# A change to a kernel

A Trainium2 kernel in Tile. Each change is traced through the code before it is run; then its result is given, and at the end why.

## The inputs

From the reference program:

~~~python
D_MODEL = 1024
BATCH = 1
SEQ = 256
DEPTH = 2
GRID_W = 64
CTX_LEN = 256
MLA_HEADS = 8
Q_LORA = 256
KV_LORA = 128
NOPE_DIM = 64
ROPE_DIM = 32
V_DIM = 64
ROPE_THETA = 10000.0
Q_BLOCK = 128
SSD_HEADS = 8
SSD_HEAD_DIM = 64
SSD_INNER = SSD_HEADS * SSD_HEAD_DIM
SSD_GROUPS = 2
SSD_STATE = 64
CONV_W = 5
CHUNK = 128
MLA_COLS = Q_LORA + KV_LORA + ROPE_DIM
XBC_DIM = SSD_INNER + 2 * SSD_GROUPS * SSD_STATE
SSD_COLS = SSD_INNER + XBC_DIM + 2 * SSD_HEADS
IN_COLS = MLA_COLS + SSD_COLS
MIX_WIDTH = MLA_HEADS * V_DIM + SSD_INNER
N_GROUPS = 4
EXPERTS_PER_GROUP = 8
N_EXPERTS = N_GROUPS * EXPERTS_PER_GROUP
TOP_K_INNER = 2
EXPERT_FF = 256
EPS = 1e-6
kernel_name = "hybrid_mla_ssd_hmoe_prefix_dit"
~~~

The reference program's inputs, by name, type and shape:

~~~text
x: float32 [1, 256, 1024]
c: float32 [1, 1024]
ctx: float32 [1, 256, 1024]
c_ctx: float32 [1024]
w_mod: float32 [2, 1024, 6144]
b_mod: float32 [2, 6144]
norm1_g: float32 [2, 1024]
norm2_g: float32 [2, 1024]
w_in: float32 [2, 1024, 1712]
q_norm_g: float32 [2, 256]
w_qb: float32 [2, 256, 768]
kv_norm_g: float32 [2, 128]
w_kvb: float32 [2, 128, 1024]
conv_w: float32 [2, 5, 768]
conv_b: float32 [2, 768]
a_log: float32 [2, 2, 8]
dt_bias: float32 [2, 2, 8]
d_skip: float32 [2, 8]
ssd_norm_g: float32 [2, 512]
w_out: float32 [2, 1024, 1024]
router_w1: float32 [2, 1024, 4]
router_b1: float32 [2, 4]
router_w2: float32 [2, 1024, 32]
router_b2: float32 [2, 32]
w_gate: float32 [2, 32, 1024, 256]
w_up: float32 [2, 32, 1024, 256]
w_down: float32 [2, 32, 256, 1024]
final_g: float32 [1024]
~~~

## The kernel

This version passes the check below. Parts that the changes do not touch are left out, as marked.

~~~python
import concourse.bass as bass
import concourse.tile as tile
from concourse import mybir
F32 = mybir.dt.float32
F32R = mybir.dt.float32r
I32 = mybir.dt.int32
AF = mybir.ActivationFunctionType
ALU = mybir.AluOpType
AX = mybir.AxisListType
PSUM = bass.MemoryType.PSUM
DRAM = bass.MemoryType.DRAM
D = 1024
EPS = 1e-6
ATT_SCALE = 96.0 ** -0.5
NE = 32
CAPS = (64, 32)
RING = 1
WHB = 4
BIG_BUFS = 10
LOOK = 3
BIG = 1.0e30
LOAD_TAGS = ("RBBBBBBBBWWWWBB", "RBBBBBBWWWWBBBB")
RAW = ("RRRBRRR", "RBBRRRR")
H2M = "AVAV"
H2A = "GGGGVVVV"
LTG = ("GV", "GV")
WG = ("GV", "GV")
MG = ("GV", "GV")
XKEY = ("gu", 0, 0)
AHEAD = ((1, "B", 1, 0), (3, "B", 2, 0), (3, "B", 3, 0))
SMALL = ({2: 'ccxx', 3: 'pppq', 4: 'yyqj', 8: 'mmMM'}, {4: 'pppq', 7: 'yyqj', 6: 'MMlk', 10: 'saom', 12: 'ccxx', 16: 'XYUZ'})
EARLY = 5
QUARTER = {"c": ("cv", 2), "x": ("xw", 2), "p": ("p", 3), "t": ("pT", 2), "y": ("yt", 2), "j": ("jk", 1), "q": ("xp", 2),
           "b": ("bm", 2), "m": ("sml", 2), "M": ("M", 4), "h": ("hx", 1)}
MTAGS = ("pppt", "tyyx")
MSMALL = 5
MBULK = (1, 0, 1, 0, 1, 0, 1, 0, 1, 0, 0, 0, 0, 0)
WOB = ("WWWW", "WWWW")
FB = (99, 5)
BMK = 6
LATE = ((15, 16, 17), (16,))
PINM = (False, True)
AH = (3, 2)
LK = (0, 1, 3, 6)
WK = 5
GB = 0
OE = "VVVVGGGG"
PIN0 = True
HB = "GV"
TK = (-1, -1, -1, -1, 0, 1, 2, 3)
EADD = ("GGGGGGGG", "GGGG")
SPOS = (13, 12)
ET = mybir.EngineType
TAIL_ENG = {ET.PE, ET.DVE, ET.Activation, ET.Pool}
FIN_ENG = {ET.PE, ET.DVE, ET.Activation, ET.Pool}
ME = {ET.PE}
MODS = (((0, 1), (0, 2), (1, 0)), ((1, 1), (1, 2)))
ATT_W = (70.0, 45.0)
SSD_W = (28.0, 15.0)
MOD_W = (28.0, 18.0)
CPK = {}
_o = 0
for _n, _w in (("n1g", 16), ("qg", 4), ("kvg", 2), ("ssg", 8), ("cw", 60), ("cb", 12), ("bsh", 16), ("bsc", 16)):
    CPK[_n] = (_o, _w)
    _o += _w
CPK_W = _o
KC = {}
_o = 0
for _n, _w in (("ident", 128), ("sel", 2), ("iota", 128), ("rope", 512), ("ropc", 2),
               ("tok", 4), ("le", 128), ("ge", 128), ("kcos", 64), ("ksin", 64)):
    KC[_n] = (_o, _w)
    _o += _w
KC_W = _o
KC_A = KC["kcos"][0]
RPK_W = 152
def _tile_kernel(tc, A, out, dbg=None):
    nc = tc.nc
    pin = tc.keep_in_program_order
    V, S, G, T = nc.vector, nc.scalar, nc.gpsimd, nc.tensor
    from contextlib import ExitStack, nullcontext
    es = ExitStack()
    cp = es.enter_context(tc.tile_pool(name="const", bufs=1))
    P = es.enter_context(tc.tile_pool(name="main", bufs=1))
    psB = es.enter_context(tc.tile_pool(name="psB", bufs=2, space=PSUM))
    psC = es.enter_context(tc.tile_pool(name="psC", bufs=2, space=PSUM))
    psY = es.enter_context(tc.tile_pool(name="psY", bufs=1, space=PSUM))
    psT = es.enter_context(tc.tile_pool(name="psT", bufs=2, space=PSUM))
    psM = es.enter_context(tc.tile_pool(name="psM", bufs=1, space=PSUM))
    dp = es.enter_context(tc.tile_pool(name="dram", bufs=1, space=DRAM))
    def bk():
        return psB.tile([128, 512], F32, tag="bk", name="bk")
    def sc():
        return psC.tile([128, 512], F32, tag="sc", name="sc")
    def py_():
        return psY.tile([128, 512], F32, tag="py", name="py")
    def tp():
        return psT.tile([128, 512], F32, tag="tp", name="tp")
    def md_():
        return psM.tile([128, 512], F32, tag="md", name="md")
    def big(name, dt=F32):
        return P.tile([128, 2048], dt, tag="big", name=name, bufs=BIG_BUFS)
    def wh(name, dt=F32):
        return P.tile([128, 2048], dt, tag="wh", name=name, bufs=WHB)
    def ringt():
        return P.tile([128, 2048], F32, tag="ring", name="ring", bufs=RING)
    def tw(tag, bufs, name, dt=F32):
        return P.tile([128, 512], dt, tag=tag, name=name, bufs=bufs)
    def t4(name):
        return P.tile([128, D], F32, tag="t4", name=name, bufs=2)
    def sm(shape, tag, bufs=1, dt=F32):
        return P.tile(shape, dt, tag=tag, name=tag, bufs=bufs)
    pinned = [False]
    def rload(src, shape, t=None, after=None):
        n = 1
        for s in shape[1:]:
            n *= s
        v = (wh("wl") if t is None else t)[:, :n]
        if after is not None:
            V.tensor_copy(v[:, 0:1], after)
        d = nc.sync.dma_start(v, src)
        if pinned[0]:
            pin(d)
        if len(shape) == 3:
            v = v.rearrange("p (a b) -> p a b", a=shape[1])
        return v
    def dump(name, ap):
        if dbg is not None and name in dbg:
            nc.gpsimd.dma_start(dbg[name], ap)
    xs = cp.tile([128, 4, D], F32, name="xs")
    kc = cp.tile([128, KC_A + 256], F32, name="kc")
    kd = cp.tile([128, KC_W - KC_A + CPK_W + RPK_W + 128], F32, name="kd")
# ... lines 132 to 135 left out
    ke = cp.tile([128, 544], F32, name="ke")
    rw, ones, rM = ke[:, 0:288].rearrange("p (k e) -> p k e", k=8), ke[:, 288:416], ke[:, 416:544].rearrange("p (t e) -> p t e", t=4)
    cc = cp.tile([128, 8, 2], F32, name="cc")
    csT = kc[:, KC_A:KC_A + 256].rearrange("p (k m) -> p k m", k=8)
    mhalf = cp.tile([128, 8], F32, name="mhalf")
    rev = cp.tile([128, 32], F32, name="rev")
    revb = cp.tile([128, 4], F32, name="revb")
# ... lines 143 to 145 left out
    for t in range(4):
        nc.sync.dma_start(xs[:, t], A["xin"][t])
    V.memset(csT, 0.0)
    V.memset(mhalf, -0.5)
    V.memset(ones, 1.0)
    for g in range(4):
        G.memset(revb[:, g:g + 1], (4 - g) * BIG)
    def kcs(n):
        o, w = KC[n]
        return kd[:, o - KC_A:o - KC_A + w] if o >= KC_A else kc[:, o:o + w]
    def cps(n, l):
        o, w = CPK[n]
        return cpk[:, o + l * (w // 2):o + (l + 1) * (w // 2)]
    ident, le, ge, iota = kcs("ident"), kcs("le"), kcs("ge"), kcs("iota")
    rope = kcs("rope").rearrange("p (a t) -> p a t", a=2)
    ropc = kcs("ropc")
    rws = {}
    kcos = kcs("kcos").rearrange("p (a t) -> p a t", a=2)
    ksin = kcs("ksin").rearrange("p (a t) -> p a t", a=2)
    S.activation(csT[:, :, 0:2], cc, AF.Silu)
    def late_consts(after):
        V.tensor_copy(kc[:, 130:131], after)
        V.tensor_copy(rpk[:, 0, 0:1], after)
        rws[0] = rw
        V.tensor_copy(kd[:, 0:1], after)
        V.tensor_copy(rws[0][:, 0, 0:1], after)
        nc.sync.dma_start(kc[:, 130:KC_A], A["kc"][:, 130:KC_A])
        nc.sync.dma_start(kd[:, 0:kd_c], A["kc"][:, KC_A:])
        nc.sync.dma_start(rpk.rearrange("p l c -> p (l c)"), A["rpk"].to_broadcast([128, 152]))
        nc.sync.dma_start(rws[0], A["rw"][0])
    def rstd_of(ss, n, dim, r=None):
        if r is None:
            r = P.tile([128, 8], F32, tag="rstd", name="rstd", bufs=4)[:, :n]
        G.tensor_scalar(r, ss, 1.0 / dim, EPS, op0=ALU.mult, op1=ALU.add)
        G.tensor_tensor(r, r, mhalf[:, :n], op=ALU.pow)
        return r
    modd = {}
    modT = {}
    def mod_norm1(l, pre=()):
        a1 = cp.tile([128, 2, 8], F32, tag="a1", name="a1", bufs=2)
        b1 = cp.tile([128, 2, 8], F32, tag="b1", name="b1", bufs=2)
        modT[l, "a1"], modT[l, "b1"] = a1, b1
        for b in range(8):
            w = pre[b] if b < len(pre) else rload(A["wm0"][l, b], [128, 8, 256], big("wm") if pre else None)
            pm = md_()
            for k in range(8):
                g = k % 4
                T.matmul(pm[32 * g:32 * g + 32, 0:256], csT[:, k, :], w[:, k], start=(k < 4), stop=(k >= 4))
            mr = tw("bm", 2, "mr")[:, 0:256]
            V.tensor_copy(mr, pm[:, 0:256])
            yield 0.9
            pt = tp()
            for s in range(2):
                T.matmul(pt[:, 2 * s:2 * s + 2], mr[:, s * 128:(s + 1) * 128], kcs("sel"), start=True, stop=True)
            V.tensor_scalar(b1[:, :, b], pt[:, 0:2], cps("bsh", l)[:, b:b + 1], None, op0=ALU.add)
            V.tensor_scalar(a1[:, :, b], pt[:, 2:4], cps("bsc", l)[:, b:b + 1], 1.0, op0=ALU.add, op1=ALU.add)
            V.tensor_scalar(a1[:, :, b], a1[:, :, b], cps("n1g", l)[:, b:b + 1], None, op0=ALU.mult)
            yield 0.1
    def qload(src, tags, after=None):
        q = []
        for n, a in enumerate(tags):
            if a == "o":
                t = kcs("rope")
            elif a == "k":
                t = kd[:, 0:512]
            elif a == "w":
                t = ke[:, 0:512]
            elif a == "l":
                t = kc[:, KC["le"][0]:KC["le"][0] + 512]
            elif a in "XYUZ":
                t = xs[:, a in "XY", (a in "YZ") * 512:(a in "YZ") * 512 + 512]
            elif a == "s":
                t2 = sm([128, D], "sact")
                t = t2[:, 0:512]
            elif a == "a":
                t = t2[:, 512:1024]
            else:
                tag, bufs = QUARTER[a]
                t = P.tile([128, 520], F32, tag=tag, name="we", bufs=bufs)[:, 0:512] if a == "q" else tw(tag, bufs, "we")
            if after is not None:
                G.tensor_copy(t[:, 0:1], after)
            nc.sync.dma_start(t, src[:, n * 512:(n + 1) * 512])
            q.append(t)
        return q
    nmod = [0]
    ahead = {}
    def load_ahead(l, point):
        for p, tag, e, h in AHEAD if l else ():
            if p == point:
                v = rload(A["wgu"][1, e, h], [128, 4, 512], {"R": ringt, "B": lambda: big("we"), "W": lambda: wh("we")}[tag]())
                ahead["gu", e, h] = [v[:, n] for n in range(4)]
    def mod_group(l, i, pre=()):
# ... lines 238 to 240 left out
        pm = md_()
        q = {}
        def chunk(k, ahead=False):
            if k not in q and k < 8:
                src = A["wmod"][l, i - 1, k]
                if k < len(pre):
                    q[k] = [pre[k][:, g * 512:(g + 1) * 512] for g in range(4)]
                elif l and nmod[0] < MSMALL:
                    q[k] = qload(src, MTAGS[k % 2])
                    nmod[0] += 1
                elif not ahead:
                    w = rload(src, [128, 2048])
                    q[k] = [w[:, g * 512:(g + 1) * 512] for g in range(4)]
            return q.get(k)
        for k in range(8):
# ... lines 256 to 265 left out
            w = chunk(k)
            chunk(k + 1, True)
            for g in range(4):
                T.matmul(pm[32 * g:32 * g + 32, :], csT[:, k, :], w[g],
                         start=(k == 0), stop=(k == 7))
            yield 0.94
        mr = bm
        V.tensor_tensor(mr, pm, bm, op=ALU.add)
        if i == 2:
            V.scalar_tensor_tensor(mr[0:64], mr[0:64], 1.0, n2[0:64], op0=ALU.add, op1=ALU.mult)
        dt_ = dp.tile([128, 512], F32, tag=f"modd{l}{i}", name=f"modd{l}{i}")
# ... lines 277 to 284 left out
        d = cp.tile([128, 2, 8], F32, tag=nm, name=nm)
        modT[l, nm] = d
# ... lines 287 to 289 left out
    def mod_bcast(l, name, who, dst):
        i, sec = {"g1": (1, 0), "sh2": (1, 1), "a2": (2, 0), "g2": (2, 1)}[name]
        a = 64 * sec + who
        nc.gpsimd.dma_start(dst.rearrange("p (a b) -> p a b", a=2),
                            modd[l, i][a:a + 33:32, :].unsqueeze(0).to_broadcast([128, 2, 512]))
        return dst
    h2d = {}
    fin = {}
    def weave(*streams):
        live = [[g, 0.0, w] for g, w in streams]
        while live:
            cur = min(live, key=lambda e: e[1] / e[2])
            try:
                cur[1] += next(cur[0])
            except StopIteration:
                live.remove(cur)
    def drain(g):
        for _ in g:
            pass
    def take(g, n):
        for _ in range(n):
            next(g, None)
    def chain(*gens):
        for g in gens:
            yield from g
    def heads(ap):
        return ap.rearrange("p (h d) -> p h d", h=8)
    def hb(ap8):
        return ap8.unsqueeze(2).to_broadcast([128, 8, 64])
    def mixer(l):
# ... lines 320 to 330 left out
        def loads(n, after=None):
            while len(wraw) < min(n, 7):
                i = len(wraw)
                wraw.append(rload(wsrc[i], [128, wlen[i]], big("wr") if RAW[l][i] == "B" else ringt(), after))
        def split(hi, lo, src, eng=V):
            S.activation(hi, src, AF.Copy)
            eng.tensor_tensor(lo, src, hi.bitcast(F32), op=ALU.subtract)
        def split_next(engs=(V, V)):
            n = len(wspl)
            w = wlen[n] // 2
            h_, l_ = wh("wh", F32R), wh("wl", F32R)
            for c in range(2):
                p = slice(c * w, (c + 1) * w)
                split(h_[:, p], l_[:, p], wraw[n][:, p], engs[c])
            wspl.append((h_[:, 0:2 * w], l_[:, 0:2 * w]))
        def weights(i):
            loads(i + 2)
            while len(wspl) < min(i + 2 - (i == 0), 7):
                split_next()
                loads(len(wspl) + 1)
            return wspl[i]
        def mm3(o, a, b, start, stop):
            T.matmul(o, a[0], b[0], start=start, stop=False)
            T.matmul(o, a[0], b[1], start=False, stop=False)
            T.matmul(o, a[1], b[0], start=False, stop=stop)
# ... lines 356 to 377 left out
        def lows():
            hLt = [big("hL", F32R).rearrange("p (k t) -> p k t", k=4) for _ in range(2)]
            hL.extend(hLt[k // 4][:, k % 4] for k in range(8))
        def transp(k, keep=None):
            pt = tp() if keep is None else keep
            for t in range(4):
                T.transpose(pt[:, t * 128:(t + 1) * 128], xn[t][:, k * 128:(k + 1) * 128], ident)
            if keep is not None:
                return pt
            if l == 0:
                S.activation(hT[k], pt, AF.Copy)
            else:
                modulate(k, pt)
        def modulate(k, src):
            a1, b1 = modT[l, "a1"], modT[l, "b1"]
            h = hT[k] if l == 0 else tw("M", 4, "hf")
            S.activation(h[:, 0:256], src[:, 0:256], AF.Identity, bias=b1[:, 1, k:k + 1], scale=a1[:, 1, k:k + 1])
            V.tensor_scalar(h[:, 256:512], src[:, 256:512], a1[:, 0, k:k + 1], b1[:, 0, k:k + 1],
                            op0=ALU.mult, op1=ALU.add)
            dump(f"hT{l}_{k}", h)
            split(hH[k], hL[k], h)
# ... lines 399 to 407 left out
            def more(n):
                while len(pre) < min(n, 8):
                    pre.append(rload(A["wm0"][0, len(pre)], [128, 8, 256], big("wm")))
# ... lines 411 to 422 left out
        else:
# ... lines 424 to 430 left out
            def turn(k, t):
                if t == 0:
                    pk[k] = tp()
                T.transpose(pk[k][:, t * 128:(t + 1) * 128], xn[t][:, k * 128:(k + 1) * 128], ident)
            def scale(t, eng, h=None):
                c = slice(0, D) if h is None else slice(h * 512, (h + 1) * 512)
                if eng is V:
                    V.tensor_scalar(xn[t][:, c], xs[:, t, c], rx[:, t], None, op0=ALU.mult)
                else:
                    S.activation(xn[t][:, c], xs[:, t, c], AF.Copy, scale=rx[:, t])
# ... lines 441 to 491 left out
        def hs_(k, sl):
            return hH[k][:, sl], hL[k][:, sl]
# ... lines 494 to 512 left out
        def g_xbc(order):
            w = None
            for blk in order:
# ... lines 516 to 524 left out
                xp = P.tile([128, 520], F32, tag="xp", name="xp", bufs=2).rearrange("p (a t) -> p a t", a=2)
# ... lines 526 to 555 left out
        def g_z():
            z_ = big("zt") if ctx_out else kvqa[:, 1024:2048]
            zts.append(z_.rearrange("p (t c) -> p t c", t=len(qtiles)))
            for s in range(2):
                w = [w.rearrange("p (k c) -> p k c", k=8) for w in weights(5 + s)]
                for t in qtiles:
                    pm = bk()
                    for k in range(8):
                        mm3(pm[:, 0:256], hs_(k, slice(t * 128, (t + 1) * 128)), [v[:, k] for v in w], k == 0, k == 7)
                    S.activation(zts[0][:, t - qtiles[0], s * 256:(s + 1) * 256], pm[:, 0:256], AF.Silu)
                    yield 2.6
# ... lines 567 to 607 left out
        sact = sm([128, D], "sact")
        spt, act = sact[:, 0:512], sact[:, 512:1024]
        def cut(src, o, n, pat=None, **kw):
            v = src[:, o:o + n]
            return v if pat is None else v.rearrange(pat, **kw)
# ... lines 613 to 653 left out
        def g_k():
            kTt = big("kT").rearrange("p (i e t) -> p i e t", i=2, e=2)
            kTs.extend(kTt[:, i] for i in range(2))
            vts.append(big("vt").rearrange("p (t c) -> p t c", t=4))
            for i in range(2):
                S.activation(kTs[i][64:128, 0, :], krT[64:128], AF.Copy)
                V.tensor_copy(kTs[i][0:64, 1, :], krT[0:64])
            yield 0.0
        def g_v():
            for t in range(4):
                pm = bk()
                T.matmul(pm, kvaT[:, t * 128:(t + 1) * 128], wkv[:, 512:1024], start=True, stop=True)
                S.activation(vts[0][:, t], pm, AF.Copy)
                yield 0.86
        oTs = []
        def otile(i, t):
            p = t // 2 if l == 0 else 0
            while len(oTs) <= p:
                oTs.append(big("oT"))
            return oTs[p].rearrange("p (k t) -> p k t", k=8)[:, 4 * i:4 * i + 4, (t % 2) * 128:(t % 2 + 1) * 128]
# ... lines 674 to 689 left out
        def scores(kq, t, e):
            kT, qT = kq
            nk = 256 if t < 2 else 512
            pm = sc()
            T.matmul(pm[:, 0:nk], qT[:, e, t * 128:(t + 1) * 128], kT[:, e, 0:nk], start=True, stop=True)
            mx = sm([128, 4], "mx", 4)
            V.reduce_max(mx[:, 1:2], pm[:, 0:nk], axis=AX.X, negate=True)
            p = tw("p", 3, "p")
            S.activation(p[:, 0:nk], pm[:, 0:nk], AF.Exp, bias=mx[:, 1:2], accum_out=mx[:, 2:3])
            V.reciprocal(mx[:, 3:4], mx[:, 2:3])
            V.tensor_scalar(p[:, 0:nk], p[:, 0:nk], mx[:, 3:4], None, op0=ALU.mult)
            return p
        def flip(t, p):
            nk = 256 if t < 2 else 512
            pt = tp()
            for k in range(nk // 128):
                T.transpose(pt[:, k * 128:(k + 1) * 128], p[:, k * 128:(k + 1) * 128], ident)
            pT = tw("pT", 2, "pT")
            S.activation(pT[:, 0:nk], pt[:, 0:nk], AF.Copy)
            return pT
        def attend(a, t, e, pT, py):
            h = 2 * a + e
            nk = 256 if t < 2 else 512
            for k in range(nk // 128):
                T.matmul(py[e * 64:(e + 1) * 64, 0:128], vts[0][:, k, h * 64:(h + 1) * 64], pT[:, k * 128:(k + 1) * 128],
                         start=(k == 0), stop=(k == nk // 128 - 1))
# ... lines 716 to 751 left out
        def g_dt():
# ... lines 753 to 780 left out
            ad = dp.tile([4, 16, 128], F32, tag=f"ad{l}", name=f"ad{l}")
# ... lines 782 to 820 left out
        def g_ssd():
# ... lines 822 to 824 left out
            for t in qtiles:
# ... lines 826 to 845 left out
                    (G if LTG[l][g] == "G" else V).tensor_tensor(Lt, fb[:, 4 * g:4 * g + 4],
                                    acs[:, 0, t, 4 * g:4 * g + 4].unsqueeze(2).to_broadcast([128, 4, 128]), op=ALU.subtract)
# ... lines 848 to 859 left out
                    (G if MG[l][g] == "G" else V).tensor_tensor(w_, w_, Lt, op=ALU.mult)
                    Ms[g] = w_
                    yield 0.1
                for d in range(2):
                    if (d, t) not in hprev:
                        continue
                    hp = hprev[d, t]
                    pi = bk()
                    for g in range(2):
                        T.matmul(pi[:, g * 256:(g + 1) * 256], cB[:, g, tk], hp, start=True, stop=True)
                    yi = P.tile([128, 520], F32, tag="xp", name="yi", bufs=2)[:, 0:512]
                    V.tensor_tensor(heads(yi), heads(pi), hb(eac[:, 0, t, 8 * d:8 * d + 8]), op=ALU.mult)
                    G.tensor_tensor(yt, yt, yi, op=ALU.add)
                    yield 0.86
                py = bk()
                for h in range(8):
                    T.matmul(py[:, h * 64:(h + 1) * 64], Ms[h // 4][:, h % 4], xt[:, t, h * 64:(h + 1) * 64], start=True, stop=True)
                V.tensor_tensor(yt, yt, py, op=ALU.add)
                V.tensor_tensor(yt, yt, zt[:, t - qtiles[0]], op=ALU.mult)
# ... lines 879 to 881 left out
                ry = rstd_of(sy, 1, 512)
                S.activation(yt, yt, AF.Copy, scale=ry)
                yield 1.75
                yield 0.01
# ... lines 886 to 888 left out
                for b in range(4):
                    V.tensor_scalar(otile(1, t)[:, b], pt[:, b * 128:(b + 1) * 128], cps("ssg", l)[:, b:b + 1], None, op0=ALU.mult)
                yield 0.44
        bulk = chain(g_xbc((4, 5, 0, 1, 2, 3)), g_z())
        take(bulk, 2)
        load_ahead(l, 2)
        drain(g_prep())
        load_ahead(l, 1)
        for n, _ in enumerate(bulk):
            if l:
                take(mods, MBULK[n])
        load_ahead(l, 0)
        wkv = rload(A["wkvb"][l], [128, 1024])
        wq = rload(A["wqb"][l], [128, 2, 1024])
        drain(g_k())
        drain(g_v())
        load_ahead(l, 3)
        weave((g_att(), ATT_W[l]), (g_ssd(), SSD_W[l]), (mods, MOD_W[l]))
        return [o.rearrange("p (k t) -> p k t", k=8) for o in oTs]
    def route_out(l, oT):
        qt = [0, 1, 2, 3] if l == 0 else [2, 3]
        nT = len(qt)
        tq = slice(qt[0], 4)
        cap = CAPS[l]
        per = 128 // cap
        whos = (1, 0) if l == 0 else (0,)
        q0 = qt[0] * 128
        nq = nT * 128
        if l == 0:
            h2d[l] = dp.tile([nT * 128, D], F32, tag=f"h2d{l}", name=f"h2d{l}")
        pairs = ((0, 1), (2, 3)) if l == 0 else ((2, 3),)
        wo = {}
        for hf in range(2):
            for b in range(2):
                wo[b, hf] = rload(A["wout"][l, b, hf], [128, 4, 512], big("wo") if WOB[l][2 * hf + b] == "B" else wh("wo"))
        R = {}
        R["lg"] = sm([128, 4, 36], "lg")
        R["m1"] = sm([128, 4, 1], "m1")
        R["v8"] = sm([128, 4, 8], "v8")
        R["k8"] = sm([128, 4, 8], "k8")
        R["key"] = sm([128, 4, 32], "key")
        R["M"] = rM
        R["pk"] = sm([128, 4, 2], "pk")
        R["sA"] = sm([128, 32], "sA")
        R["rv"] = tw("hx", 1, "rv").rearrange("p (t k c e) -> p t k c e", t=4, k=2, c=2)
        if l:
            R["sid"] = sm([128, 2, 2, 8], "sid")
            boff = sm([128, 8], "boff")
            V.tensor_scalar(boff, iota[:, 0:8], -128.0, 32.0 * cap, op0=ALU.mult, op1=ALU.add)
        ca, cz = tw("bm", 2, "ca"), tw("bm", 2, "cz")
        lm = ca[:, 0:128].rearrange("p (t e) -> p t e", t=4)
        tt = ca[:, 128:256].rearrange("p (t e) -> p t e", t=4)
        t4_ = ca[:, 256:272].rearrange("p (t e) -> p t e", t=4)
        cbs = cz[:, 0:144].rearrange("p (t e) -> p t e", t=4)
# ... lines 943 to 945 left out
        for who in whos:
            rwp[who] = tw("sml", 2, "rwp")[:, 0:288].rearrange("p (k e) -> p k e", k=8)
            V.tensor_tensor(rwp[who], rws[l], modT[l, "a2"][:, who].unsqueeze(2).to_broadcast([128, 8, 36]), op=ALU.mult)
            pr = md_()
            for k in range(8):
                T.matmul(pr[:, 0:36], modT[l, "sh2"][:, who, k:k + 1].to_broadcast([128, 128]), rws[l][:, k],
                         start=(k == 0), stop=(k == 7))
            V.tensor_tensor(cbs[:, 2 - 2 * who:4 - 2 * who] if who == 0 else cbs[:, 0:2],
                            pr[:, 0:36].unsqueeze(1).to_broadcast([128, 2, 36]),
                            rpk[:, l, 40:76].unsqueeze(1).to_broadcast([128, 2, 36]), op=ALU.add)
        g1t = sm([128, D], "sact") if l == 0 else big("g1")[:, 0:D]
        g1 = {}
        def g1_load(who):
            g1[who] = mod_bcast(l, "g1", who, g1t)
        g1_load(whos[0])
        ab = {}
        abt = big("ab") if l == 0 else None
        def ab_load(who):
            t_ = abt
            ab[who] = (mod_bcast(l, "a2", who, t_[:, 0:1024]), mod_bcast(l, "sh2", who, t_[:, 1024:2048]))
# ... lines 966 to 974 left out
        def halves(src, n, th, nh, tl, nl, eng):
            hi = (P.tile([128, 520], F32R, tag=th, name="hi", bufs=nh))[:, 0:n] if th == "xp" else tw(th, nh, "hi", F32R)[:, 0:n]
            lo = (P.tile([128, 520], F32R, tag=tl, name="lo", bufs=nl))[:, 0:n] if tl == "xp" else tw(tl, nl, "lo", F32R)[:, 0:n]
            S.activation(hi, src, AF.Copy)
            eng.tensor_tensor(lo, src, hi.bitcast(F32), op=ALU.subtract)
            return hi, lo
        def mul(t, b, po, tag=("yt", 2)):
            xm[t, b] = tw(*tag, "tmp")
            V.tensor_tensor(xm[t, b], po, g1[1 if t < 2 else 0][:, b * 512:(b + 1) * 512], op=ALU.mult)
        def add(t, b, eng):
            x_ = xs[:, t, b * 512:(b + 1) * 512]
            eng.tensor_tensor(x_, x_, xm.pop((t, b)), op=ALU.add)
        def sqr(t, b):
            S.activation(tw("jk", 1, "junk"), xs[:, t, b * 512:(b + 1) * 512], AF.Square, accum_out=ss2[:, t, b:b + 1])
        def mean(t, b, other):
            G.tensor_scalar((r2 if other else sq)[:, t], ss2[:, t, b:b + 1], 1.0 / D, sq[:, t] if other else EPS,
                            op0=ALU.mult, op1=ALU.add)
        def root(t):
            G.tensor_tensor(r2[:, t], r2[:, t], mhalf[:, 0:1], op=ALU.pow)
        def turn(t, b):
            pt = tp()
            for k in range(4):
                T.transpose(pt[:, k * 128:(k + 1) * 128], xs[:, t, (4 * b + k) * 128:(4 * b + k + 1) * 128], ident)
            pts[t, b] = pt
        def keep(t, b, eng):
            x_ = tw("M", 4, "xT").rearrange("p (k t) -> p k t", k=4)
            src = pts.pop((t, b)).rearrange("p (k t) -> p k t", k=4)
            if eng is V:
                V.tensor_copy(x_, src)
            else:
                S.activation(x_, src, AF.Copy)
            xTs[t, b] = x_
        def rmat(t, b):
            for k in range(4 * b, 4 * b + 4):
                T.matmul(prv[t], xTs[t, b][:, k % 4], rwp[1 if t < 2 else 0][:, k], start=(k == 0), stop=(k == 7))
# ... lines 1010 to 1014 left out
        def onehot(t):
            j = t - qt[0]
            for k in range(2):
                if (j % 2, k) == (0, 0):
                    oht.append(tw("bm" if l else "pT", 2, "oh"))
                o_ = (j % 2) * 256 + k * 128
                oh[t, k] = oht[-1][:, o_:o_ + 128].rearrange("p (a b) -> p a b", a=per)
                V.tensor_scalar(oh[t, k], iota[:, 0:cap].unsqueeze(1).to_broadcast([128, per, cap]), pkf[:, t, k:k + 1], None, op0=ALU.is_equal)
        def tokens(t):
            j = t - qt[0]
            for k in range(2):
                V.tensor_scalar(R["rv"][:, t, k, 0], keyf[:, t], k8[:, t, k:k + 1], kcs("tok")[:, j:j + 1],
                                op0=ALU.is_equal, op1=ALU.mult)
        def pick(pair):
            s2 = slice(pair[0], pair[0] + 2)
            for t in pair:
                V.scalar_tensor_tensor(lgf[:, t], prv[t], r2[:, t], cbs[:, t], op0=ALU.mult, op1=ALU.add)
            if pair[0] != qt[0]:
                before(pair)
            V.reduce_max(m1f[:, s2], lgf[:, s2, 0:4], axis=AX.X)
            for t in pair:
                V.scalar_tensor_tensor(t4_[:, t], lgf[:, t, 0:4], m1f[:, t], revb, op0=ALU.is_equal, op1=ALU.mult)
            V.reduce_max(gr[:, s2, 0:1], t4_[:, s2], axis=AX.X)
            for t in pair:
                V.scalar_tensor_tensor(lm[:, t].rearrange("p (g e) -> p g e", g=4), t4_[:, t].unsqueeze(2).to_broadcast([128, 4, 8]),
                                       gr[:, t, 0:1], lgf[:, t, 4:36].rearrange("p (g e) -> p g e", g=4),
                                       op0=ALU.subtract, op1=ALU.add)
            for t in pair:
                V.max(v8[:, t], lm[:, t])
            for t in pair:
                V.scalar_tensor_tensor(tt[:, t], lm[:, t], v8[:, t, 1:2], rev, op0=ALU.is_ge, op1=ALU.mult)
            for t in pair:
                V.scalar_tensor_tensor(keyf[:, t], lm[:, t], v8[:, t, 0:1], tt[:, t], op0=ALU.is_ge, op1=ALU.add)
            for t in pair:
                V.max(k8[:, t], keyf[:, t])
            for t in pair:
                V.tensor_scalar(Mf[:, t], keyf[:, t], k8[:, t, 1:2], None, op0=ALU.is_ge)
        def before(pair):
            j = pair[0] - qt[0]
            for i in range(j):
                T.matmul(pos[:, 32 * j:32 * j + 64], ones, Mf[:, i:i + 1].to_broadcast([128, 2, 32]), start=(i == 0), stop=False)
        def place(pair):
            s2 = slice(pair[0], pair[0] + 2)
            M, pk = Mf[:, s2], pkf[:, s2]
            j = pair[0] - qt[0]
            pp = pos[:, 32 * j:32 * j + 64]
            T.matmul(pp, lt, M, start=(j == 0), stop=False)
            T.matmul(pp[:, 32:64], ones, M[:, 0], start=False, stop=True)
            for t in pair:
                for k in range(2):
                    V.scalar_tensor_tensor(tk2[:, t, k], keyf[:, t], k8[:, t, k:k + 1], pp[:, 32 * (t - pair[0]):32 * (t - pair[0]) + 32],
                                           op0=ALU.is_equal, op1=ALU.mult)
            V.reduce_sum(pk, tk2[:, s2], axis=AX.X)
            if l:
                sd = sm([128, 2, 2], "sd")
                ob = sm([128, 2, 2], "ob")
                er = sm([128, 2, 2], "er")
                V.scalar_tensor_tensor(er, k8[:, s2, 0:2], 1.0, k8[:, s2, 0:2], op0=ALU.is_ge, op1=ALU.subtract)
                V.scalar_tensor_tensor(sd, er, 64.0 * cap, pk, op0=ALU.mult, op1=ALU.add)
                V.tensor_scalar(ob, pk, float(cap), 1.0e6, op0=ALU.is_ge, op1=ALU.mult)
                V.tensor_tensor(sd, sd, ob, op=ALU.add)
                for i in range(2):
                    V.tensor_tensor(R["sid"][:, i], sd[:, i].unsqueeze(2).to_broadcast([128, 2, 8]),
                                    boff.unsqueeze(1).to_broadcast([128, 2, 8]), op=ALU.add)
                return
            for t in pair:
                onehot(t)
            spread(pair)
        def spread(pair):
            j = pair[0] - qt[0]
            for t in pair:
                for k in range(2):
                    T.matmul(slt[:, 32 * (j // 2):32 * (j // 2) + 32], oh[t, k].rearrange("p a b -> p (a b)"), R["rv"][:, t, k, 0],
                             start=(t % 2 == 0 and k == 0), stop=(t % 2 == 1 and k == 1))
            if j == 0:
                V.tensor_copy(R["sA"], slt[:, 0:32])
        def h2a(t, b, eng):
            c = slice(b * 512, (b + 1) * 512)
            a2b = ab[1 if t < 2 else 0][0]
            if b == 0:
                hres[t] = t4("h2")
                dump(f"x1_{l}_{t}", xs[:, t])
            h2 = hres[t]
            if eng is V:
                V.scalar_tensor_tensor(h2[:, c], xs[:, t, c], r2[:, t], a2b[:, c], op0=ALU.mult, op1=ALU.mult)
            else:
                S.activation(h2[:, c], xs[:, t, c], AF.Copy, scale=r2[:, t])
        def h2p(t, b):
            c = slice(b * 512, (b + 1) * 512)
            if b == 0:
                hres[t] = t4("h2")
            G.tensor_tensor(hres[t][:, c], xs[:, t, c], ab[1 if t < 2 else 0][0][:, c], op=ALU.mult)
        def h2s(t, b):
            h2 = hres[t][:, b * 512:(b + 1) * 512]
            S.activation(h2, h2, AF.Copy, scale=r2[:, t])
        def h2m(t, b):
            c = slice(b * 512, (b + 1) * 512)
            G.tensor_tensor(hres[t][:, c], hres[t][:, c], ab[1 if t < 2 else 0][0][:, c], op=ALU.mult)
        def h2b(t, b, eng):
            c = slice(b * 512, (b + 1) * 512)
            eng.tensor_tensor(hres[t][:, c], hres[t][:, c], ab[1 if t < 2 else 0][1][:, c], op=ALU.add)
        def h2w(t):
            (nc.sync if t < 2 else nc.scalar).dma_start(h2d[l][t * 128:(t + 1) * 128, :], hres[t])
            dump(f"h2_{l}_{t}", hres[t])
        def emit_h2(pair):
            for t in pair:
                m = S if H2M[t] == "A" else V
                for b in range(2):
                    h2a(t, b, m)
                    if m is S:
                        h2m(t, b)
                    h2b(t, b, V if H2A[2 * t + b] == "V" else G)
                h2w(t)
        prev = None
        for pair in pairs:
            last = pair[0] == 2
            banks = {}
            def prod(k, t, b, ops):
                o2, w2 = ops
                if k == 0:
                    banks[b, t] = sc() if b else bk()
                tk = slice((t - pair[0]) * 128, (t - pair[0] + 1) * 128)
                for n, (x, y) in enumerate(((0, 0), (0, 1), (1, 0))):
                    T.matmul(banks[b, t], o2[x][:, tk], w2[b][y], start=(k == 0 and n == 0), stop=(k == 7 and n == 2))
            held = None
            for k in range(8):
                o2 = halves(oT[pair[0] // 2 - qt[0] // 2][:, k], 256, "cv", 2, "xp", 2, G if prev and OE[k] == "G" else V)
                if last and k == 7:
                    lo = P.tile([128, D], F32R, tag="t4", name="lo", bufs=2)
                    w2 = []
                    for b in range(2):
                        hi = tw("M", 4, "hi", F32R)
                        S.activation(hi, wo[b, 1][:, 3], AF.Copy)
                        V.tensor_tensor(lo[:, b * 512:(b + 1) * 512], wo[b, 1][:, 3], hi.bitcast(F32), op=ALU.subtract)
                        w2.append((hi, lo[:, b * 512:(b + 1) * 512]))
# ... lines 1150 to 1188 left out
        with tc.manual_schedule(engines=TAIL_ENG):
# ... lines 1190 to 1218 left out
            root(3)
            keep(2, 1, V)
            rmat(2, 1)
            sqr(2, 1)
            mean(2, 1, 1)
            root(2)
            if l == 0:
                h2p(2, 1)
            keep(3, 1, V)
            rmat(3, 1)
            if l == 0:
                h2s(2, 0)
                h2s(2, 1)
                h2a(3, 0, V)
                h2b(3, 0, G)
                h2a(3, 1, V)
                h2b(3, 1, G)
                h2w(3)
            pick(prev)
            if l == 0:
                h2b(2, 0, G if HB[0] == "G" else V)
                h2b(2, 1, G if HB[1] == "G" else V)
                h2w(2)
                for t in prev:
                    tokens(t)
            place(prev)
        gt4 = sm([128, 2, 4, 1], "gt")
        R["gt4"] = gt4
        e4 = sm([128, 4, 4], "e4")
        pt_ = sm([128, 4, 1], "pt_")
        dv = sm([128, 4, 1], "dv")
        gt = gt4[:, :, tq]
        def gates():
            V.tensor_tensor(e4[:, tq], lgf[:, tq, 0:4], m1f[:, tq].to_broadcast([128, nT, 4]), op=ALU.subtract)
            V.tensor_tensor(dv[:, tq], v8[:, tq, 1:2], v8[:, tq, 0:1], op=ALU.subtract)
            S.activation(e4[:, tq], e4[:, tq], AF.Exp)
            S.activation(gt[:, 1], dv[:, tq], AF.Exp)
            V.reduce_sum(pt_[:, tq], e4[:, tq], axis=AX.X)
            V.tensor_scalar(dv[:, tq], gt[:, 1], 1.0, None, op0=ALU.add)
            V.tensor_tensor(pt_[:, tq], pt_[:, tq], dv[:, tq], op=ALU.mult)
            V.reciprocal(gt[:, 0], pt_[:, tq])
            V.tensor_tensor(gt[:, 1], gt[:, 1], gt[:, 0], op=ALU.mult)
        R["gates"] = gates
        if l:
            for t in (2, 3):
                hres[t] = t4("h2")
                dump(f"x1_{l}_{t}", xs[:, t])
                S.activation(hres[t], xs[:, t], AF.Copy, scale=r2[:, t])
        R.update(pos=pos, slt=slt, oh=oh, hres=hres, cap=cap, per=per, nT=nT, qt=qt, onehot=onehot, tokens=tokens)
        return R
    def moe(l, R):
# ... lines 1270 to 1274 left out
        def add_gu(b, part):
            ex = list(range(b * per, (b + 1) * per))
            seq.extend(("gu", e, part) for e in ex)
        def add_dn(b):
            hs = (0, 1) if lastl and b == nb - 1 else (2,)
            seq.extend(("dn", e, h) for h in hs for e in range(b * per, (b + 1) * per))
# ... lines 1281 to 1295 left out
        def load(i, after=None):
# ... lines 1297 to 1299 left out
            if key[0] == "dn" and key[2] < 2:
                w = loaded.get(("dn", key[1], 2))
                if w is None:
                    w = {"B": big, "W": wh, "R": lambda n: ringt()}[LOAD_TAGS[l][nslot[0] % len(LOAD_TAGS[l])]]("we")
                    nslot[0] += 1
                    w = w.rearrange("p (k c) -> p k c", k=2)
# ... lines 1306 to 1318 left out
        def ensure(n):
            while ptr[0] < min(n, len(seq)):
                if seq[ptr[0]] not in seen:
                    load(ptr[0])
                ptr[0] += 1
        def get(*key):
            if key not in loaded:
                ensure(seq.index(key) + 1)
            return loaded.pop(key)
        slt, pos, oh = R["slt"], R["pos"], R["oh"]
        cmi = sm([128, 1], "cmi", 1, I32)
        def count():
            pc = pos[:, 128:160]
            for i, t in enumerate(qt):
                T.matmul(pc, ones, R["M"][:, t], start=(i == 0), stop=(i == nT - 1))
            cmx = sm([128, 1], "cmx")
            V.reduce_max(cmx, pc, axis=AX.X)
            V.tensor_copy(cmi, cmx)
# ... lines 1337 to 1340 left out
        for i in SMALL[l]:
            if i not in LATE[l]:
                load(i)
        pinned[0] = False
        ensure(len(SMALL[l]) + len(LOAD_TAGS[l]))
        rv, gt4, k8, key = R["rv"], R["gt4"], R["k8"], R["key"]
        tid = sm([128, 4, 16], "tid")
# ... lines 1348 to 1350 left out
        if l == 0:
            idx = sm([128, 16], "idx", 1, I32)
            for e in range(per):
                rows = slice(e * cap, (e + 1) * cap)
                V.tensor_tensor(idx[rows, 0:nb], sv[rows, 1, :, e], R["sA"][rows].rearrange("p (b e) -> p b e", e=per)[:, :, e], op=ALU.add)
        def gather(b):
            if l:
# ... lines 1358 to 1362 left out
                    V.scalar_tensor_tensor(q, iota, R["sid"][:, j, 1, b:b + 1], q, op0=ALU.is_equal, op1=ALU.add)
                    xgs[b].append(q)
                return
            xgs[b] = sm([128, D], "sact") if b % 3 == 2 else t4("xg")
            G.indirect_dma_start(out=xgs[b], out_offset=None, in_=h2d[l][:],
                                 in_offset=bass.IndirectOffsetOnAxis(ap=idx[:, b:b + 1], axis=0),
                                 bounds_check=nT * 128 - 1, oob_is_err=False)
        if l:
            ptb = tw("sml", 2, "PT")
        gate = None
        for b in range(AH[l]):
            gather(b)
            if l == 0 and b == GB:
                gate = sm([128, 1], "gate")
                pin(G.tensor_copy(gate, iota[:, 0:1]))
        if l == 0:
            count()
            R["gates"]()
            S.activation(sm([128, 1], "warm"), mhalf[:, 0:1], AF.Silu)
            fallback(l, R, gt4, cmi)
            for i in LATE[l]:
                load(i, gate)
        def slots():
            if l:
                R["gates"]()
                for t in qt:
                    R["onehot"](t)
                    R["tokens"](t)
            for t in qt:
                for k in range(2):
                    V.tensor_scalar(rv[:, t, k, 1], key[:, t], k8[:, t, k:k + 1], gt4[:, k, t], op0=ALU.is_equal, op1=ALU.mult)
            n = 0
            for t in qt:
                for k in range(2):
                    T.matmul(slt[:, 32 if l else 64:96], oh[t, k].rearrange("p a b -> p (a b)"),
                             rv[:, t, k, 0 if l else 1:2].rearrange("p c e -> p (c e)"), start=(n == 0), stop=(n == 2 * nT - 1))
                    n += 1
            for e in range(per):
                rows = slice(e * cap, (e + 1) * cap)
                V.tensor_copy(gs[rows, 0:nb], sv[rows, 2, :, e])
                if l:
                    V.tensor_copy(tid[rows, 0, 0:nb], sv[rows, 1, :, e])
                else:
                    V.tensor_tensor(tid[rows, 0, 0:nb], sv[rows, 1, :, e], R["sA"][rows].rearrange("p (b e) -> p b e", e=per)[:, :, e], op=ALU.add)
        if l:
            S.activation(sm([128, 1], "warm"), mhalf[:, 0:1], AF.Silu)
        g2 = {}
        def gate2():
            if l == 0:
                g2t = big("g2")
                for who in (1, 0):
                    g2_ = mod_bcast(l, "g2", who, g2t[:, who * 1024:(who + 1) * 1024])
                    g2[who] = [g2_[:, 0:512], g2_[:, 512:1024]]
                return
            g2[0] = []
            for h in range(2):
                g2[0].append(tw("bm", 2, "g2"))
                nc.gpsimd.dma_start(g2[0][h], modd[l, 2][64 + 32 * h:65 + 32 * h, :].to_broadcast([128, 512]))
# ... lines 1421 to 1425 left out
        def step(n=1):
            for _ in range(n):
                next(comb[0], None)
        def stage_b(b):
            xg = xgs.pop(b)
            h_ = []
            a2, b2 = (modT[l, "a2"], modT[l, "sh2"]) if l else (None, None)
            for kk in range(2):
                pt = tp()
# ... lines 1435 to 1456 left out
        def stage_c(b, part):
            if part == 0:
                pgs[b] = bk()
            pg = pgs[b]
            ex = list(range(b * per, (b + 1) * per))
            w = [get("gu", e, part) for e in ex]
            for k in range(4):
                for i in range(per):
                    c = slice(i * cap, (i + 1) * cap)
                    T.matmul(pg[c], xgT[b][part][:, k, c], w[i][k], start=(part == 0 and k == 0), stop=(part == 1 and k == 3))
        def stage_d1(b):
            pg = pgs.pop(b)
            sa = P.tile([128, 520], F32, tag="xp", name="sa", bufs=2)[:, 0:512] if l else tw("pT", 2, "sa")
            S.activation(sa[:, 0:256], pg[:, 0:256], AF.Silu)
            V.tensor_tensor(sa[:, 0:256], sa[:, 0:256], pg[:, 256:512], op=ALU.mult)
            sgs[b] = sa
        def stage_d2(b):
            sa = sgs[b]
            pt = tp()
            for k in range(2):
                T.transpose(pt[:, k * 128:(k + 1) * 128], sa[:, k * 128:(k + 1) * 128], ident)
            V.tensor_copy(sa[:, 256:512], pt[:, 0:256])
# ... lines 1479 to 1499 left out
        def stage_p(b):
            Pm[b] = tw("p", 3, "P", F32R)
            for j in range(nT):
                V.tensor_scalar(Pm[b][:, j * 128:(j + 1) * 128], iota, tid[:, j, b:b + 1], None, op0=ALU.is_equal)
        def stage_y(b, hs=(0, 1)):
            pd = pds[b]
            ys = []
            for h in hs:
                yh = tw("cv", 2, "yh", F32R)
                yl = tw("xw", 2, "yl", F32R)
                S.activation(yh, pd[h], AF.Copy, scale=gs[:, b:b + 1])
                V.scalar_tensor_tensor(yl, pd[h], gs[:, b:b + 1], yh.bitcast(F32), op0=ALU.mult, op1=ALU.subtract)
                ys.append((yh, yl))
            yss[b] = ys
        def stage_e(b, hs=(0, 1), eng=None, alt=False):
            ys = yss.pop(b)
            pm = Pm[b]
# ... lines 1517 to 1528 left out
        def sqr(t, h, src):
            S.activation(tw("jk", 1, "junk"), src, AF.Square, accum_out=ssx[:, t, h:h + 1])
            G.tensor_scalar(rx[:, t], ssx[:, t, h:h + 1], 1.0 / D, rx[:, t] if h else EPS, op0=ALU.mult, op1=ALU.add)
            if h:
                G.tensor_tensor(rx[:, t], rx[:, t], mhalf[:, 0:1], op=ALU.pow)
        def fold(b, who):
            y = tw("bm", 2, "yf")
            V.scalar_tensor_tensor(y, pds[b][1], gs[:, b:b + 1], g2[who][1], op0=ALU.mult, op1=ALU.mult)
            return y
# ... lines 1538 to 1582 left out
            def heads_():
                stage_y(b, (0,))
                for who in (1, 0):
                    y[who] = fold(b, who)
            def low(t):
                ys = yss[b][0]
                po = py_() if t % 2 else tp()
                T.matmul(po, Pm[b][:, t * 128:(t + 1) * 128], ys[0], start=True, stop=False)
                T.matmul(po, Pm[b][:, t * 128:(t + 1) * 128], ys[1], start=False, stop=True)
                tm[t] = tw(*(("yt", 2) if t % 2 else ("xw", 2)), "tmp")
                V.tensor_tensor(tm[t], po, g2[1 if t < 2 else 0][0], op=ALU.mult)
            def high(t):
                pc[t] = bk()
                T.matmul(pc[t], pm[:, t * 128:(t + 1) * 128], y[1 if t < 2 else 0], start=True, stop=True)
            def add(t, h):
                x_ = xs[:, t, h * 512:(h + 1) * 512]
                (V if h or t == 3 else G).tensor_tensor(x_, x_, pc[t] if h else tm[t], op=ALU.add)
                S.activation(tw("jk", 1, "junk"), x_, AF.Square, accum_out=ssx[:, t, h:h + 1])
            def mean(t, h):
                end = h != (t == 3)
                G.tensor_scalar(rx[:, t], ssx[:, t, h:h + 1], 1.0 / D, rx[:, t] if end else EPS, op0=ALU.mult, op1=ALU.add)
                if end:
                    G.tensor_tensor(rx[:, t], rx[:, t], mhalf[:, 0:1], op=ALU.pow)
# ... lines 1606 to 1639 left out
    def fallback(l, R, gt4, cmi):
# ... lines 1641 to 1644 left out
        with tc.If(cnt > cap):
            fb = [] if l else [big("fb"), big("fb")]
            def part(n, tag, bufs):
                return tw(tag, bufs, "f" + tag) if l else fb[n // 4][:, (n % 4) * 512:(n % 4 + 1) * 512]
            rv = part(0, "hx", 1).rearrange("p (t k c e) -> p t k c e", t=4, k=2, c=2)
# ... lines 1650 to 1709 left out
    for l in range(2):
        oT = mixer(l)
        R = route_out(l, oT)
        moe(l, R)
    es.close()
def _arrays(inputs):
# ... lines 1716 to 1720 left out
    a["cc"] = c_(np.stack([f["c"][0], f["c_ctx"]], -1).reshape(8, 128, 2).transpose(1, 0, 2))
    a["wm0"] = c_(f["w_mod"][:, :, 0:2048].reshape(2, 8, 128, 2, 8, 128).transpose(0, 4, 2, 1, 3, 5).reshape(2, 8, 128, 2048))
    a["wmod"] = c_(f["w_mod"][:, :, 2048:].reshape(2, 8, 128, 2, 2048).transpose(0, 3, 1, 2, 4))
    a["bmod"] = c_(f["b_mod"].reshape(2, 3, 4, 512))
# ... lines 1725 to 1753 left out
    kcn["ident"] = np.eye(128, dtype=f32)
    kcn["sel"] = (i[:, None] % 32 == np.arange(2)[None, :]).astype(f32)
    kcn["le"] = (i[:, None] <= i[None, :]).astype(f32)
    kcn["ge"] = (i[:, None] >= i[None, :]).astype(f32)
    kcn["iota"] = np.tile(np.arange(128, dtype=f32), (128, 1))
    inv = f32(10000.0) ** (-np.arange(8, dtype=f32) / f32(8))
    row, cl = np.repeat(np.arange(4), 64), np.tile(np.arange(64), 4)
# ... lines 1761 to 1767 left out
    rt *= f32(ATT_SCALE)
    kcn["rope"] = rt[:, :, 256:].reshape(128, 512)
    kcn["ropc"] = rt[:, :, 0]
    kcn["kcos"] = np.concatenate([cos, cos], 1).reshape(2, 128, 32).transpose(1, 0, 2).reshape(128, 64)
    kcn["ksin"] = np.concatenate([-sin, sin], 1).reshape(2, 128, 32).transpose(1, 0, 2).reshape(128, 64)
    kcn["tok"] = (np.arange(4)[None, :] * 128 + i[:, None]).astype(f32)
    a["kc"] = c_(np.concatenate([kcn[n] for n in KC], 1).astype(f32))
    return a
def _build(nc, arrays, dbg_shapes=None):
    A = {k: nc.dram_tensor(k, v.shape, mybir.dt.from_np(v.dtype), kind="ExternalInput").ap() for k, v in arrays.items()}
    out = nc.dram_tensor("out", (256, D), F32, kind="ExternalOutput").ap()
    dbg = {k: nc.dram_tensor("dbg_" + k, s, F32, kind="ExternalOutput").ap() for k, s in (dbg_shapes or {}).items()}
    with tile.TileContext(nc) as tc:
        _tile_kernel(tc, A, out, dbg)
def kernel(**inputs):
    import concourse.bacc as bacc
    from concourse.bass_utils import run_bass_kernel_spmd
    arrays = _arrays(inputs)
    nc = bacc.Bacc("TRN2", target_bir_lowering=False, num_devices=1)
    _build(nc, arrays)
    r = run_bass_kernel_spmd(nc, [arrays], core_ids=[0])
    return r.results[0]["out"].reshape(1, 256, D)
~~~

## The check

Each version is built for the chip and then run in the instruction-level simulator with its race detector on. The run must end, and the outputs must be finite and agree with the reference within bounds. A version can fail by a data race, a semaphore race, a deadlock, NaN or inf, wrong values, a read of memory that it has not written, or a refusal by the build. The simulator fills memory that was never written with NaN and refuses most reads of bytes that still belong to an earlier tile. Tile gives a tile its slot at its first write; tiles of one tag take their slots in the order in which the code first writes them, while other ready work may be reordered; a deadlock over slots is found when the kernel is built. The race detector takes semaphore waits and drains, with what follows from them, as order. Queue order serves between TensorE's matmuls and transposes, except in the row-tile case below; on another engine it does not order a compute instruction's write after an earlier compute instruction's read, whatever the distance. It also counts as data races, when nothing orders them, two engines on one PSUM bank and 32-partition quadrant, reads included; two matmuls from different row tiles of one tiling mode into one bank and quadrant; and two Pool instructions in which different Q7 cores both read or both write the same 16 partitions, the cores being counted from each operand's start partition. A wait on an engine's compute instruction covers its earlier compute instructions. Most reads of SBUF or PSUM bytes last written under another tensor's name are refused, padding included.

## Change 1, to the kernel above

~~~diff
--- before.py
+++ after.py
@@ -19,7 +19,7 @@
 BIG_BUFS = 10
 LOOK = 3
 BIG = 1.0e30
-LOAD_TAGS = ("RBBBBBBBBWWWWBB", "RBBBBBBWWWWBBBB")
+LOAD_TAGS = ("RBBBBWWWWBBBBBB", "RBBBBBBWWWWBBBB")
 RAW = ("RRRBRRR", "RBBRRRR")
 H2M = "AVAV"
 H2A = "GGGGVVVV"
@@ -54,7 +54,7 @@
 TAIL_ENG = {ET.PE, ET.DVE, ET.Activation, ET.Pool}
 FIN_ENG = {ET.PE, ET.DVE, ET.Activation, ET.Pool}
 ME = {ET.PE}
-MODS = (((0, 1), (0, 2), (1, 0)), ((1, 1), (1, 2)))
+MODS = (((0, 1), (0, 2)), ((1, 1), (1, 2)))
 ATT_W = (70.0, 45.0)
 SSD_W = (28.0, 15.0)
 MOD_W = (28.0, 18.0)
@@ -201,6 +201,40 @@
             V.tensor_scalar(a1[:, :, b], pt[:, 2:4], cps("bsc", l)[:, b:b + 1], 1.0, op0=ALU.add, op1=ALU.add)
             V.tensor_scalar(a1[:, :, b], a1[:, :, b], cps("n1g", l)[:, b:b + 1], None, op0=ALU.mult)
             yield 0.1
+    def mod_next(l):
+        a1 = cp.tile([128, 2, 8], F32, tag="a1", name="a1", bufs=2)
+        b1 = cp.tile([128, 2, 8], F32, tag="b1", name="b1", bufs=2)
+        modT[l, "a1"], modT[l, "b1"] = a1, b1
+        off = sm([128, 8], "off")
+        G.tensor_scalar(off, cps("bsc", l), 1.0, None, op0=ALU.add)
+        G.tensor_tensor(off, off, cps("n1g", l), op=ALU.mult)
+        tiles = [big("wm") for _ in range(4)]
+        def fetch(b):
+            nc.sync.dma_start(tiles[b % 4], A["wm0"][l, b])
+        for b in range(4):
+            fetch(b)
+        yield
+        def rows(b):
+            w = tiles[b % 4].rearrange("p (k c) -> p k c", k=8)
+            pm = bk()
+            for k in range(8):
+                g = k % 4
+                T.matmul(pm[32 * g:32 * g + 32, 0:256], csT[:, k, :], w[:, k], start=(k < 4), stop=(k >= 4))
+            if b < 4:
+                fetch(b + 4)
+            mr = sm([128, 256], "mr", 2)
+            S.activation(mr, pm[:, 0:256], AF.Copy)
+            return pm, mr
+        cur = rows(0)
+        for b in range(8):
+            pm, mr = cur
+            if b < 7:
+                cur = rows(b + 1)
+            for s in range(2):
+                T.matmul(pm[:, 256 + 2 * s:258 + 2 * s], mr[:, s * 128:(s + 1) * 128], kcs("sel"), start=True, stop=True)
+            S.activation(b1[:, :, b], pm[:, 256:258], AF.Identity, bias=cps("bsh", l)[:, b:b + 1])
+            S.activation(a1[:, :, b], pm[:, 258:260], AF.Identity, bias=off[:, b:b + 1], scale=cps("n1g", l)[:, b:b + 1])
+            yield
     def qload(src, tags, after=None):
         q = []
         for n, a in enumerate(tags):
@@ -921,7 +955,9 @@
         for hf in range(2):
             for b in range(2):
                 wo[b, hf] = rload(A["wout"][l, b, hf], [128, 4, 512], big("wo") if WOB[l][2 * hf + b] == "B" else wh("wo"))
-        R = {}
+        nxt = mod_next(1) if l == 0 else iter(())
+        take(nxt, 1)
+        R = {"next": nxt}
         R["lg"] = sm([128, 4, 36], "lg")
         R["m1"] = sm([128, 4, 1], "m1")
         R["v8"] = sm([128, 4, 8], "v8")
@@ -1077,6 +1113,8 @@
                     V.tensor_tensor(R["sid"][:, i], sd[:, i].unsqueeze(2).to_broadcast([128, 2, 8]),
                                     boff.unsqueeze(1).to_broadcast([128, 2, 8]), op=ALU.add)
                 return
+            if pair[0] == 2:
+                take(nxt, 1)
             for t in pair:
                 onehot(t)
             spread(pair)
@@ -1234,6 +1272,7 @@
                 h2a(3, 1, V)
                 h2b(3, 1, G)
                 h2w(3)
+            take(nxt, 3)
             pick(prev)
             if l == 0:
                 h2b(2, 0, G if HB[0] == "G" else V)
@@ -1378,6 +1417,7 @@
         if l == 0:
             count()
             R["gates"]()
+            drain(R["next"])
             S.activation(sm([128, 1], "warm"), mhalf[:, 0:1], AF.Silu)
             fallback(l, R, gt4, cmi)
             for i in LATE[l]:
@@ -1783,7 +1823,7 @@
     import concourse.bacc as bacc
     from concourse.bass_utils import run_bass_kernel_spmd
     arrays = _arrays(inputs)
-    nc = bacc.Bacc("TRN2", target_bir_lowering=False, num_devices=1)
+    nc = bacc.Bacc("TRN2", target_bir_lowering=False, num_devices=1, dynamic_dma_scratch_size=8192)
     _build(nc, arrays)
     r = run_bass_kernel_spmd(nc, [arrays], core_ids=[0])
     return r.results[0]["out"].reshape(1, 256, D)
~~~

### Trace

1. Hunks in order.
- `LOAD_TAGS[0]` becomes `RBBBBWWWWBBBBBB`. It still has one R, ten B and four W (tags `ring`, `big`, `wh`).
- `MODS[0]` loses `(1, 0)`, layer 1's first modulation group.
- New generator `mod_next`: tags `a1`/`b1` (bufs 2), `off` (one slot), four `big` tiles, `bk` banks, tag `mr` (two slots of 1024 bytes).
- `route_out` creates it for l = 0, takes one step and stores it in `R`.
- `place` takes one step for pair (2,3), the tail takes three before `pick(prev)`, and `moe` drains it before `fallback`.
- `dynamic_dma_scratch_size=8192` is passed to the builder.

2. Steps by hand. The first take writes `off` and issues fetches 0 to 3. `take(nxt, 3)` runs `rows(0)`, then b=0 with `rows(1)`, b=1 with `rows(2)`, b=2 with `rows(3)`. The take in `place` runs b=3 with `rows(4)`. The drain runs b=4 with `rows(5)`, up to b=6 with `rows(7)`, then b=7 alone. All eight columns of `a1` and `b1` are written. For l = 1, `iter(())` is exhausted safely by `next(g, None)`, and `place` returns early there anyway.

3. Are the weights right on the second lap? `rows(0)` reads `tiles[0]`, then `fetch(4)` rewrites the same tile; `rows(3)` issues `fetch(7)`, and `rows(4)` reads `tiles[0]`. It is the same tile object, so the write after the matmul reads and the read after the DMA are tracked accesses. Source `A["wm0"][l, b]` is [128, 2048], matching the tile. Block 7 sits in `tiles[3]` and is read by `rows(7)`. Each block is read once from its own data.

4. Values. The old code computes `(pt + bsc + 1) * n1g`. The new one computes `pt * n1g + off`, where `off = (bsc + 1) * n1g`. Shift is `pt + bsh` both ways. ACTIVATE computes func(scale*in + bias), with [128,1] operands allowed. Column pairs 256:258 and 258:260 match s = 0 and s = 1. The outputs are [128, 2] with step 8, in SBUF. Agreement follows up to rounding.

5. PSUM flags. For each g, k=g has start and k=g+4 has stop, giving four column tiles of 32 partitions with K=128, so there are no different row tiles. All 128 partitions of columns 0:256 are written. The selection matmuls then use start=True in the same bank. Does that damage the sums? The Trainium skill's PSUM page says `first_mm` clears bits, not data, and `mr` was already copied; the selection matmuls read `mr`, so they follow that copy. The second selection matmul clears the first's bits after it has finished, and nothing accumulates there. The ScalarE reads of 256:260 follow in code, and same-bank accesses by two engines are serialized by tracking.

6. `bk` has two slots. At b, `pm` of b and of b+1 are live; `rows(b+2)` comes after the final reads of b. `mr` has two slots and the same lifetime. Can earlier holders block it? `banks[0, 2]` and `banks[0, 3]` hold both `bk` slots for the last pair, but `rmat(2, 0)` and `rmat(3, 0)` need their blocks added into `xs`, which needs the product banks read. Those reads therefore come before the take. Where `prv`, `pos` and `slt` are allocated is left out. If a `prv` sat in `bk`, its last reader is the DVE op at the start of `pick`, and `mod_next` adds no DVE instruction, so DVE would reach it while PE waits. Printed lines do not place `pos` or `slt` in `bk`; this stays a residual risk.

7. Between the step in `place` and the drain, one `bk` is held by `rows(4)`. The printed code there is `gates` (no PSUM), the gathers and `count` (existing `pos`). `stage_c` takes `bk` only later. There is no circular wait here.

8. `big` slots: 10. In layer 0 `route_out`, two `oT`, four `wm` and one `ab` make 7. `moe` then issues its loads before the drain. The printed `ensure(len(SMALL[l]) + len(LOAD_TAGS[l]))` covers 19 sequence entries, of which four are SMALL. Whether 15, 16, 17 are skipped there is left out, but the passing version needs it: ten B loads plus two `fb` would exceed 10 before any consumer. With three skipped, the first 12 tags gave 8 B + 3 W; plus two `fb` is exactly 10.

9. Same count now: R, BBBB, WWWW, BBB = 7 B. With four `wm` live that is 11, so the seventh B waits for a `wm` release. Does that release depend on the blocked load? `rows(4)` to `rows(7)` need only fetches 4 to 7, all earlier in code, plus `csT`, `bk` and `mr`. No later sync DMA is needed, so the wait ends. At `fallback`: 7 + 2 = 9. The late loads add 3 B, giving 10, as before.

10. W count before `fallback` rises from 3 to 4, filling all `WHB = 4`. Would `fallback` need a `wh` slot? Its printed start takes two `big` and slices parts of them; the rest is left out. The four `wo` tiles end their use with the products, so the loads themselves are served. No failure follows from printed lines.

11. Later cycle: loads reuse a tag order with the same totals, and `g2` takes one `big` after a weight is consumed. A blocked load waits for earlier weights, whose consumers need only earlier loads. It closes.

12. Removal of `(1, 0)`: its products were `modT[1, "a1"]` and `b1`; their reader, `modulate` in layer 1, comes after the drain. The `a1` tag has two slots, so layer 0's tile survives. How `MODS` is walked is left out; a shorter tuple is all that changed.

13. Pool: `off` is written and reread on identical partitions, so the same Q7 cores own them. Both inputs are SBUF constants. `mr` and `off` add 2080 bytes of data; the scratch shrinks from 16 KiB to 8 KiB per partition, so space grows. Can the smaller rings hold a DMA? A gather has 128 rows and `mod_bcast` 256 runs over 16 engines, which is small against 8192 bytes of 16-byte descriptors.

14. Weighing: no certain fault. The riskiest new access is the pair of live `bk` banks beside the `wm` tiles held into `moe`; it is closed by `drain(R["next"])` standing before `fallback`, with all fetches ahead of the blocked load. Remaining doubt lies in the bank allocation of `pos`/`slt` and in `fallback`'s tags. The forecast is that the version passes.

Verdict before the run: it passes the check (chance of passing: 75 in 100).

### Result

The version passed the check. It also gave the right result on a Trainium2 chip.

## Why change 1 passed

A near version deadlocked:

~~~text
DeadlockException: Deadlock detected!
Tile ring_3853 (needed by I-3854, InstDMACopy from kernel.py::120) is waiting for a slot of tag 'ring' (without tag= or offset=, a tile's tag is its name) of pool 'main' (bufs=1); all of that tag's slots are held by ring_3041.
Tile bk_3162 (needed by I-3163, InstMatmult from kernel.py::222) is waiting for a slot of tag 'bk' (without tag= or offset=, a tile's tag is its name) of pool 'psB' (bufs=2); all of that tag's slots are held by bk_3132, bk_3147.
Tile xg_3591 (needed by I-3594, InstDMACopy from kernel.py::1406) is waiting for a slot of tag 't4' of pool 'main' (bufs=2); all of that tag's slots are held by xg_3102, xg_3108.
[cut]
~~~

From that version to this one:

~~~diff
--- before.py
+++ after.py
@@ -223,5 +223,5 @@
             if b < 4:
                 fetch(b + 4)
-            mr = P.tile([128, 520], F32, tag="xp", name="mr", bufs=2)[:, 0:256]
+            mr = sm([128, 256], "mr", 2)
             S.activation(mr, pm[:, 0:256], AF.Copy)
             return pm, mr
@@ -1824,5 +1824,5 @@
     from concourse.bass_utils import run_bass_kernel_spmd
     arrays = _arrays(inputs)
-    nc = bacc.Bacc("TRN2", target_bir_lowering=False, num_devices=1)
+    nc = bacc.Bacc("TRN2", target_bir_lowering=False, num_devices=1, dynamic_dma_scratch_size=8192)
     _build(nc, arrays)
     r = run_bass_kernel_spmd(nc, [arrays], core_ids=[0])
~~~

The riskiest place is the rest of `mod_next`, finished by `drain(R["next"])` inside `moe`, after the first expert loads in code order. `SMALL[0]` gives entries 3 and 4 the strings `'pppq'` and `'yyqj'`. Each has one `q`, and `QUARTER` maps `q` to `("xp", 2)`. Those two weight tiles take both `xp` slots and keep them until `stage_c`, which comes after the drain.

In the near version `mr` also used `xp`. `rows(4)` wrote its `mr` before the loads. The `mr` of `rows(5)` came behind both `q` tiles, so it could get no slot. Its bank could not be copied out, `rows(6)` took the other bank, and `rows(7)` found none. The message fits: `bk_3162`, needed by a matmul, waits on `bk_3132` and `bk_3147`. That these are blocks 7, 5 and 6 is likely, since the message is cut and shows no `xp` line. `stage_c` takes its `bk` after that, so the weights were never consumed; the waits on `ring` and `t4` likely follow.

`mr = sm([128, 256], "mr", 2)` removes the link: both slots belong to `mod_next` alone and are freed by its own selection matmuls. The rule is slot order by first write, from the check's text; the message agrees with it, though no `xp` line is shown. The smaller scratch likely only makes room; 16 KiB with the new tag is not run.

The trace in hindsight. Step 6 decided it: `mr` has two slots with the same lifetime as the two banks. It never says why a private tag matters, and step 7 lists `gates`, the gathers and `count` between the take and the drain without the `SMALL` loads, whose two `q` tiles occupy `xp`. The real risk is thus closed only in part.

Steps 8 to 10 rested on left-out lines of `load` and `fallback`, step 6 on the unseen homes of `prv`, `pos` and `slt`, and step 12 on the walk of `MODS`. The build settles that none of these closes a slot cycle; the chip run shows that the 8192-byte scratch of step 13 served this kernel there.

To carry over. When a generator is suspended across weight prefetches, list every tag those prefetches take, down to the per-letter map, and check that none of the generator's later tiles shares a tag whose slots they fill until a consumer placed after the generator.
